# A change to a kernel

A Trainium2 kernel in Tile for eight cores. Each change is traced through the code before it is run; then its result is given, and at the end why.

## The inputs

From the reference program:

~~~python
D_MODEL = 1024
BATCH = 1
SEQ = 512
DEPTH = 2
CHUNK = 64
Q_BLOCK = 128
EPS = 1e-6
ML_HEADS = 4
ML_HD = 256
ML_W = ML_HEADS * ML_HD
ML_CONV = 4
GLA_HEADS = 4
GLA_DK = 64
GLA_DV = 128
GLA_WK = GLA_HEADS * GLA_DK
GLA_W = GLA_HEADS * GLA_DV
GLA_RANK = 16
GLA_TAU = 16.0
DSA_HEADS = 4
DSA_HD = 128
DSA_W = DSA_HEADS * DSA_HD
IDX_HEADS = 8
IDX_DIM = 64
TOPK_MAX = 256
REL_BUCKETS = 32
REL_MAX_DIST = 128
D_MIX = ML_W + GLA_W + DSA_W
COLUMN_LAYOUT = (
    ('ml_q', ML_W), ('ml_k', ML_W), ('ml_v', ML_W), ('ml_o', ML_W), ('ml_z', ML_W),
    ('ml_i', ML_HEADS), ('ml_f', ML_HEADS),
    ('gla_q', GLA_WK), ('gla_k', GLA_WK), ('gla_v', GLA_W), ('gla_a', GLA_RANK), ('gla_r', GLA_W),
    ('dsa_q', DSA_W), ('dsa_k', DSA_W), ('dsa_v', DSA_W), ('dsa_z', DSA_W),
    ('idx_q', IDX_HEADS * IDX_DIM), ('idx_k', IDX_DIM), ('idx_w', IDX_HEADS),
)
N_IN = sum(width for _, width in COLUMN_LAYOUT)
kernel_name = 'hybrid_mlstm_gla_dsa_block'
def setup_float32(seed: int = 0) -> dict:
    key = jax.random.key(0)
    ks = jax.random.split(key, 16)
    f32 = jnp.float32
    def nrm(k, shape, scale):
        return jax.random.normal(k, shape, f32) * scale
    x = nrm(ks[0], (BATCH, SEQ, D_MODEL), 1.0)
    norm_g = 1.0 + nrm(ks[1], (DEPTH, D_MODEL), 0.02)
    w_in = nrm(ks[2], (DEPTH, D_MODEL, N_IN), D_MODEL ** -0.5)
    ml_conv_w = nrm(ks[3], (DEPTH, ML_CONV, 2 * ML_W), ML_CONV ** -0.5)
    ml_conv_b = nrm(ks[4], (DEPTH, 2 * ML_W), 0.02)
    ml_b_i = nrm(ks[5], (DEPTH, ML_HEADS), 0.1)
    ml_b_f = jnp.linspace(3.0, 6.0, ML_HEADS, dtype=f32)[None, :] + nrm(ks[6], (DEPTH, ML_HEADS), 0.1)
    ml_norm_g = 1.0 + nrm(ks[7], (DEPTH, ML_W), 0.02)
    gla_w_a = nrm(ks[8], (DEPTH, GLA_RANK, GLA_WK), GLA_RANK ** -0.5)
    gla_b_a = nrm(ks[9], (DEPTH, GLA_WK), 0.02)
    gla_norm_g = 1.0 + nrm(ks[10], (DEPTH, GLA_W), 0.02)
    dsa_q_g = 1.0 + nrm(ks[11], (DEPTH, DSA_HD), 0.02)
    dsa_k_g = 1.0 + nrm(ks[12], (DEPTH, DSA_HD), 0.02)
    w_out = nrm(ks[13], (DEPTH, D_MIX, D_MODEL), D_MIX ** -0.5)
    rel_bias = nrm(ks[14], (REL_BUCKETS, DSA_HEADS), 0.2)
    return {'x': x, 'norm_g': norm_g, 'w_in': w_in, 'ml_conv_w': ml_conv_w, 'ml_conv_b': ml_conv_b,
            'ml_b_i': ml_b_i, 'ml_b_f': ml_b_f, 'ml_norm_g': ml_norm_g, 'gla_w_a': gla_w_a,
            'gla_b_a': gla_b_a, 'gla_norm_g': gla_norm_g, 'dsa_q_g': dsa_q_g, 'dsa_k_g': dsa_k_g,
            'w_out': w_out, 'rel_bias': rel_bias}
def setup_float32(seed=0):
    import zlib
    import numpy as np
    out = dict(_drawn_inputs(seed))
    spreads = {}
    factors = {'ml_conv_b': 7.647,
     'ml_b_i': 64.0,
     'ml_norm_g': 4.67,
     'gla_b_a': 8.0,
     'gla_norm_g': 7.009,
     'dsa_q_g': 8.0,
     'dsa_k_g': 8.0,
     'rel_bias': 19.316}
    for name, (base, spread) in spreads.items():
        noise = np.random.default_rng([zlib.crc32(name.encode()), seed]).standard_normal(out[name].shape)
        drawn = base * np.exp(spread * noise) if base else spread * noise
        out[name] = jnp.asarray(drawn.astype(out[name].dtype))
    for name, factor in factors.items():
        out[name] = (out[name] * factor).astype(out[name].dtype)
    return out
def setup_inputs():
    return {k: jnp.asarray(v).astype(jnp.bfloat16) for k, v in setup_float32(0).items()}
~~~

## The kernel

This version passes the check below. Parts that the changes do not touch are left out, as marked.

~~~python
import math
import numpy as np
import ml_dtypes
from concourse import mybir, bass
ACT = mybir.ActivationFunctionType
ALU = mybir.AluOpType
AX = mybir.AxisListType
bf = mybir.dt.bfloat16
f32 = mybir.dt.float32
EPS = 1e-6
G8 = [list(range(8))]
OFF = {}
# ... lines 13 to 18 left out
    OFF[_n] = _o
    _o += _w
ML = dict(q=0, k=256, v=512, o=768, z=1024, i=1280, f=1281, dk=1282, dv=1410)
GD = dict(iq=0, ik=512, iw=576, gq=584, gk=648, gv=712, gr=840, ga=968, dq=984, dz=1496)
# ... lines 23 to 53 left out
def kernel(tc, ins, outs):
    nc = tc.nc
    V, S, P, T, SY = nc.vector, nc.scalar, nc.gpsimd, nc.tensor, nc.sync
    pid = nc.partition_id()
    hd = pid % 4
# ... lines 59 to 61 left out
    c_idf = nc.inline_tensor(np.eye(128, dtype=np.float32), name="c_idf")
# ... lines 63 to 72 left out
    with tc.sbuf_pool(name="sb", bufs=1) as sp, tc.psum_pool(name="ps", bufs=1) as pp, tc.tile_pool(name="dr", bufs=1, space=bass.MemoryType.DRAM) as dp:
        def mm(shape=(128, 512)):
            return pp.tile(list(shape), f32, name="mm", tag="mm", bufs=4)
        def tp(shape=(128, 512)):
            return pp.tile(list(shape), bf, name="tp", tag="tp", bufs=2)
        def ac(shape=(128, 512)):
            return pp.tile(list(shape), f32, name="ac", tag="ac", bufs=2)
        def tpf(shape=(128, 512)):
            return pp.tile(list(shape), f32, name="tpf", tag="tp", bufs=2)
        pools = [sp]
        def st(shape, dt=f32, name=None, **kw):
            return pools[-1].tile(list(shape), dt, name=name, **kw)
        def keep(shape, dt=f32, name=None, **kw):
            return sp.tile(list(shape), dt, name=name, tag=name, **kw)
        def local(fn, nm, *a):
            with tc.sbuf_pool(name=nm, bufs=1, reuse_waits="tile") as q:
                pools.append(q)
                fn(*a)
                pools.pop()
        xs = st([128, 4, 1024], bf, "xs", tag="big")
        xv = ins["x"][0].rearrange("(n p) d -> p n d", p=128)
        idb = st([128, 128], bf, "idb")
# ... lines 95 to 122 stand in the diff
        P.memset(mhalf[:], -0.5)
        W = [st([128, 8, WCOLS], bf, f"W{l}") for l in range(2)]
        wo = [st([128, 16, 128], bf, f"wo{l}") for l in range(2)]
        ysA = st([128, 512], bf, "ysA")
        ysB = st([128, 512], bf, "ysB")
        kvs = st([128, 1024], bf, "kvs")
# ... lines 129 to 136 stand in the diff
            P.tensor_scalar(out, in_, 1.0 / n, EPS, ALU.mult, ALU.add)
            P.tensor_tensor(out=out, in0=out, in1=mhalf[: out.shape[0], : out.shape[1]], op=ALU.pow)
        rs = st([128, 4], f32, "rs")
        hrs = st([128, 4], f32, "hrs")
        rs2 = st([128, 4], f32, "rs2")
        rsh = st([128, 4], f32, "rsh")
# ... lines 143 to 193 stand in the diff
        def load(l, dst, src, n):
            wv = ins["w_in"][l].rearrange("(k p) c -> p k c", p=128)
            return W[l][:, :, dst:dst + n], wv[:, :, src]
        def ml_loads(l):
            def ld(nm):
                o, i = load(l, ML[nm], bass.ds(hd * 256 + OFF["ml_" + nm], 256), 256)
                SY.dma_start(out=o, in_=i)
            c = Ctx()
            for nm, col in (("dk", "dsa_k"), ("dv", "dsa_v")):
                o, i = load(l, ML[nm], bass.ds(hd * 128 + OFF[col], 128), 128)
# ... lines 204 to 222 stand in the diff
            SY.dma_start(out=c.g[:], in_=ins["ml_norm_g"][l][bass.ds(hd * 256, 256)].rearrange("(d p) -> p d", p=128))
            return c
        def gd_loads(l, c, part):
            def small(o, i):
                SY.dma_start(out=o, in_=i)
            def head(nm, col, n):
                o, i = load(l, GD[nm], bass.ds(hd * n + OFF[col], n), n)
# ... lines 230 to 252 left out
            else:
                for nm in ("z", "q"):
                    o, i = load(l, GD["d" + nm], slice(OFF["dsa_" + nm], OFF["dsa_" + nm] + 512), 512)
                    SY.dma_start(out=o, in_=i)
        def wo_loads(l):
            cs = bass.ds(pid * 128, 128)
            w = ins["w_out"][l]
            for a in range(2):
                SY.dma_start(out=wo[l][:, 8 * a:8 * a + 8, :], in_=w[1024 * a:1024 * a + 1024, cs].rearrange("(k p) c -> p k c", p=128))
        def proj(c, w, ct):
# ... lines 263 to 269 stand in the diff
        def ml1(l, c):
# ... lines 271 to 307 stand in the diff
            V.tensor_copy(biff[:], c.bif[:])
            c.gf = gf = st([128, 2], f32, "gf")
            V.tensor_copy(gf[:], c.g[:])
# ... lines 311 to 346 stand in the diff
                V.scalar_tensor_tensor(qk[:], th[:], 1.0, cv[:], ALU.add, ALU.mult)
                c.qk[ct] = qk
            def pa_(n):
                pa = mm()
                for k in range(8):
                    T.matmul(pa[:], lhsT=X[k][:, n * 128:(n + 1) * 128], rhs=w[:, k, 512:1024], start=k == 0, stop=k == 7)
                S.activation(c.vt[:, n, 0:256], pa[:, 0:256], ACT.Copy, scale=rs[:, n:n + 1])
                S.activation(c.to[:, n, :], pa[:, 256:512], ACT.Tanh, scale=hrs[:, n:n + 1])
# ... lines 355 to 361 left out
            def gate0():
                V.tensor_scalar(li[:], ifc[:, 0, :], biff[:, 0:1], None, ALU.add)
                V.tensor_scalar(xf[:], ifc[:, 1, :], biff[:, 1:2], None, ALU.add)
                S.activation(t1[:], xf[:], ACT.Abs)
                S.activation(t1[:], t1[:], ACT.Exp, scale=-1.0)
                S.activation(t1[:], t1[:], ACT.Ln, bias=1.0)
                lf = c.lf
                V.scalar_tensor_tensor(lf[:, 0:4], xf[:], 0.0, t1[:], ALU.min, ALU.subtract)
                V.tensor_copy(lf[:, 5:6], lf[:, 0:1])
                V.tensor_tensor(lf[:, 6:7], lf[:, 0:1], lf[:, 1:2], ALU.add)
                V.tensor_tensor(lf[:, 7:8], lf[:, 6:7], lf[:, 2:3], ALU.add)
            def gate1():
                lf = c.lf
                Fp = tpf((128, 4))
                T.matmul(Fp[:], lhsT=trif, rhs=lf[:, 0:4], start=True, stop=False)
                T.matmul(Fp[:], lhsT=onesf[:], rhs=lf[:, 4:8], start=False, stop=True)
                V.tensor_copy(Fs[:], Fp[:])
                V.tensor_tensor(a[:], li[:], Fs[:], ALU.subtract)
                V.tensor_copy(ab[:], a[:].unsqueeze(2).to_broadcast([128, 4, 128]))
            def gate2():
                Ap = tpf()
                for n in range(4):
                    T.matmul(Ap[:, n * 128:(n + 1) * 128], lhsT=ab[:, n, :], rhs=idf[:], start=True, stop=True)
                Mb = st([128, 4, 128], f32, "Mb")
                c.Mf = Mb[:].rearrange("p a b -> p (a b)")
                V.tensor_tensor_scan(c.Mf, Ap[:], zer[:].to_broadcast([128, 512]), 0.0, ALU.max, ALU.max)
                c.Md = st([128, 4, 128], f32, "Md")
                V.tensor_tensor(c.Md[:], Mb[:], mskf.unsqueeze(1).to_broadcast([128, 4, 128]), ALU.add)
                mx = st([128, 4, 128], f32, "mx")
                V.tensor_tensor(mx[:], Mb[:], idf[:].unsqueeze(1).to_broadcast([128, 4, 128]), ALU.mult)
                Mc = st([128, 4], f32, "Mc")
                V.tensor_reduce(Mc[:], mx[:], AX.X, ALU.add)
# ... lines 394 to 412 stand in the diff
            ml3(c)
        def ml_qk(c):
            c.Wt = []
            for i in range(4):
                n = 512 - 128 * i
                E = st([128, n], f32, f"E{i}", tag=f"E{i}")
                S.activation(E[:, 0:128], c.Md[:, i, :], ACT.Exp, scale=-1.0, bias=c.a[:, i:i + 1])
# ... lines 420 to 427 left out
        def ml3(c):
            Wt = c.Wt
            w4 = st([128, 4, 256], f32, "w4", tag="w4")
# ... lines 431 to 434 left out
            for n in range(4):
                ps = mm()
                for i in range(n + 1):
                    T.matmul(ps[:, 0:257], lhsT=Wt[i][:, 128 * (n - i):128 * (n - i) + 128], rhs=c.vt[:, i, 0:257], start=i == 0, stop=i == n)
# ... lines 439 to 455 stand in the diff
            V.tensor_scalar(ysB[:], pts[1][:], c.gf[:, 1:2], None, ALU.mult)
        def gd1(l, c):
# ... lines 458 to 478 stand in the diff
            S.activation(sgn[:], pw[:], ACT.Sign)
            dsg = st([128, 8, 128], bf, "dsg")
            V.tensor_tensor(dsg[:], idb[:].unsqueeze(1).to_broadcast([128, 8, 128]), sgn[:].unsqueeze(2).to_broadcast([128, 8, 128]), ALU.mult)
            iqT = st([128, 4, 128], bf, "iqT")
            for q2 in range(2):
                ps = mm((128, 256))
                for q in range(2):
                    for k in range(8):
# ... lines 487 to 492 stand in the diff
                pr = slice(64 * (h % 2), 64 * (h % 2) + 64)
                T.matmul(qs[h][:], lhsT=iqT[pr, h // 2, :], rhs=ikT[pr, :], start=True, stop=True)
                rh = st([128, 512], bf, "rh", tag="rh", bufs=4)
                if h % 2 == 0:
                    S.activation(rh[:], qs[h][:], ACT.Relu, scale=aiw[:, h:h + 1])
# ... lines 498 to 506 left out
            def vra(n, k0=0, k1=8):
                if k0 == 0:
                    vp[n] = tpf()
                for k in range(k0, k1):
                    T.matmul(vp[n][:, 0:272], lhsT=X[k][:, n * 128:(n + 1) * 128], rhs=w[:, k, GD["gv"]:GD["gv"] + 272], start=k == 0, stop=k == 7)
            def vra_out(n):
                ps = vp[n]
                S.activation(c.at[:, n, :], ps[:, 256:272], ACT.Copy, scale=rs[:, n:n + 1])
# ... lines 515 to 534 stand in the diff
            sm = st([128, 512], f32, "sm")
            q = st([128, 8], f32, "qst")
            V.scalar_tensor_tensor(sm[:], sc[:], 1.0, radm[:], ALU.mult, ALU.mult, accum_out=q[:, 0:1])
            sn = st([128, 512], f32, "sn")
            P.tensor_tensor(out=sn[:], in0=sm[:], in1=admT[:, 0:512], op=ALU.add)
# ... lines 540 to 546 left out
            V.scalar_tensor_tensor(q[:, 5:6], q[:, 4:5], rowc[:, 2:3], q[:, 1:2], ALU.mult, ALU.add)
            V.reciprocal(q[:, 7:8], q[:, 6:7])
            V.tensor_scalar(c.s[:], sn[:], q[:, 5:6], q[:, 7:8], ALU.add, ALU.mult)
        def bias_stores():
            SY.dma_start(out=scr[:].rearrange("(p f) -> p f", p=128), in_=bsb[:].rearrange("p a b -> p (a b)"))
            skew = scr[127:127 + 128 * 2559].rearrange("(p f) -> p f", f=2559)
            for h in range(4):
# ... lines 554 to 566 stand in the diff
            P.tensor_tensor(out=c.tr[:], in0=c.tr[:], in1=c.rr[:], op=ALU.mult)
            P.tensor_tensor(out=c.rr[:], in0=c.rr[:], in1=c.tr[:], op=ALU.add)
            pat = tp()
            for n in range(4):
                T.transpose(pat[0:16, n * 128:(n + 1) * 128], c.at[:, n, :], idb[:])
            aT = st([16, 512], bf, "aT")
            S.activation(aT[:], pat[0:16, :], ACT.Copy)
# ... lines 574 to 595 left out
            pq = mm()
# ... lines 597 to 646 left out
            V.tensor_tensor(qkI[:], pq[:].rearrange("p (a b) -> p a b", a=4), Ex[:], ALU.mult)
        def gd3(l, c, kvr):
            uu, pe_, gv, rr, smf, cc8, ju, qkI = c.uu, c.pe, c.gv, c.rr, c.smf, c.cc8, c.ju, c.qkI
            L = []
            def logits(h):
                ps = mm()
# ... lines 653 to 670 stand in the diff
            V.tensor_scalar(cc8[:, 2:3], cc8[:, 1:2], 7.0, None, ALU.min)
            j8 = st([128, 8], f32, "j8")
            V.scalar_tensor_tensor(j8[:], io8[:, 0:8], cc8[:, 2:3], m8[:], ALU.is_equal, ALU.mult, accum_out=cc8[:, 3:4])
            mneg = st([128, 512], bf, "mneg")
# ... lines 675 to 680 stand in the diff
            kBt = st([128, 4, 64], bf, "kBt")
            S.activation(kBt[:].rearrange("p a b -> p (a b)"), ptb[:, 0:256], ACT.Copy)
            sps = tpf()
            for n in range(3):
                T.matmul(sps[0:64, n * 128:(n + 1) * 128], lhsT=kBt[:, n, :], rhs=gv[:, n, :], start=True, stop=True)
# ... lines 686 to 692 stand in the diff
            yd = st([128, 4, 128], bf, "yd")
# ... lines 694 to 700 left out
            pts = {}
# ... lines 702 to 705 left out
            def trp(h):
                pts[h] = tp()
                for n in range(4):
                    T.transpose(pts[h][:, n * 128:(n + 1) * 128], Pm[h][:, n * 128:(n + 1) * 128], idb[:])
            def cpt(h):
                V.tensor_copy(PT[h][:], pts[h][:])
            def pv(h):
                for n in range(4):
# ... lines 714 to 728 stand in the diff
            cpt(0)
            for n in range(4):
                on = o[:, n * 128:(n + 1) * 128]
                T.matmul(on, lhsT=AT[:, n, :], rhs=gv[:, n, :], start=True, stop=n == 0)
                if n > 0:
                    T.matmul(on, lhsT=qkB[0:64, n, :], rhs=Sb[:, n - 1, :], start=False, stop=True)
# ... lines 735 to 757 left out
            for n in range(4):
                V.scalar_tensor_tensor(yg[:, n, :], o[:, n * 128:(n + 1) * 128], sso[:, n:n + 1], rr[:, n, :], ALU.mult, ALU.mult)
                T.transpose(pty[:, n * 128:(n + 1) * 128], yg[:, n, :], idb[:])
            S.activation(ysB[:], pty[:], ACT.Copy, scale=smf[:, 1:2])
        admT = st([128, 1024], bf, "admT")
        rowc = st([128, 4], f32, "rowc")
        io8 = st([128, 10], f32, "io8")
        gown = st([128, 1], bf, "gown")
# ... lines 766 to 772 stand in the diff
                if body is not None:
                    body()
                cc.wait_inc(cc.sems[0], inc, acquire=[dst[:]])
        def const_loads():
            SY.dma_start(out=trm[:], in_=c_tri[:, :])
            SY.dma_start(out=admT[:], in_=c_adm[bass.ds(hd * 128, 128), :])
            SY.dma_start(out=rowc[:], in_=c_row[bass.ds(hd * 128, 128), :])
            SY.dma_start(out=io8[:], in_=c_io[:, :])
# ... lines 781 to 788 left out
        for l in range(2):
            c = ctx[l][1]
            with tc.If(pid < 4) as cond:
                if l == 0:
                    ctx[0][0] = ml_loads(0)
                    const_loads()
                local(ml1, f"ml1_{l}", l, ctx[l][0])
# ... lines 796 to 805 stand in the diff
                    gd_loads(1, c, 2)
# ... lines 807 to 812 stand in the diff
                    if l == 0:
                        ctx[1][0] = ml_loads(1)
                    local(ml2, f"ml2_{l}", l, ctx[l][0])
                with cond.Else():
                    with tc.manual_schedule(engines=GE):
# ... lines 818 to 828 left out
            yA = st([128, 8, 512], bf, "yA", tag="yA")
            yB = st([128, 8, 512], bf, "yB", tag="yB")
            with tc.collective(replica_groups=G8, shared_outs=[yA[:], yB[:]], sems=2) as cc:
                pat_ = "R p f -> S p R f"
                ia = cc.remote_dma_broadcast_einops(yA[:], ysA[:], remote_sem=cc.sems[0], repeat=pat_)
                ib = cc.remote_dma_broadcast_einops(yB[:], ysB[:], remote_sem=cc.sems[1], repeat=pat_)
                cc.wait_inc(cc.sems[0], ia, acquire=[yA[:]])
# ... lines 836 to 841 stand in the diff
                    gd_loads(1, ctx[1][1], 1)
                wo_loads(1)
                ps = mm()
                for h in range(4):
                    T.matmul(ps[:], lhsT=wo[0][:, 2 * h, :], rhs=yA[:, h, :], start=h == 0, stop=False)
                    T.matmul(ps[:], lhsT=wo[0][:, 12 + h, :], rhs=yA[:, 4:8, h * 128:(h + 1) * 128], start=False, stop=False)
# ... lines 848 to 854 left out
                sq = st([128, 512], bf, "sq")
# ... lines 856 to 867 left out
                X = [rxx[:, k, 0:512] for k in range(8)]
                Xall = rxx[:, :, 0:512]
            else:
                pq = [mm((128, 256)) for _ in range(2)]
                for n in range(4):
                    o = pq[n // 2][:, (n % 2) * 128:(n % 2) * 128 + 128]
                    sl = slice(n * 128, (n + 1) * 128)
                    if n % 2 == 0:
                        T.matmul(pq[n // 2][:], lhsT=zerb[:, 0:128], rhs=onesb[:, 0:256], start=True, stop=False)
                    for h in range(4):
                        T.matmul(o, lhsT=yA[:, h, sl], rhs=wo[1][:, 2 * h, :], start=False, stop=False)
                        T.matmul(o, lhsT=yA[:, 4 + n, h * 128:(h + 1) * 128], rhs=wo[1][:, 12 + h, :], start=False, stop=False)
                    T.matmul(o, lhsT=x1[:, sl], rhs=idf[:], start=False, stop=False)
# ... lines 881 to 898 stand in the diff
                        )
        region.__exit__(None, None, None)
~~~

## The check

Each version is built for the chip and then run in the instruction-level simulator with its race detector on. The run must end, and the outputs must be finite and agree with the reference within bounds. A version can fail by a data race, a semaphore race, a deadlock, NaN or inf, wrong values, a read of memory that it has not written, or a refusal by the build. The simulator fills memory that was never written with NaN and refuses most reads of bytes that still belong to an earlier tile. Tile gives a tile its slot at its first write; tiles of one tag take their slots in the order in which the code first writes them, while other ready work may be reordered; a deadlock over slots is found when the kernel is built. The race detector takes semaphore waits and drains, with what follows from them, as order. Queue order serves between TensorE's matmuls and transposes, except in the row-tile case below; on another engine it does not order a compute instruction's write after an earlier compute instruction's read, whatever the distance. It also counts as data races, when nothing orders them, two engines on one PSUM bank and 32-partition quadrant, reads included; two matmuls from different row tiles of one tiling mode into one bank and quadrant; and two Pool instructions in which different Q7 cores both read or both write the same 16 partitions, the cores being counted from each operand's start partition. A wait on an engine's compute instruction covers its earlier compute instructions. Most reads of SBUF or PSUM bytes last written under another tensor's name are refused, padding included.

## Change 1, to the kernel above

~~~diff
--- before.py
+++ after.py
@@ -95,28 +95,27 @@
         S.dma_start(out=idb[:], in_=c_idb[:, :])
         for n in range(4):
             SY.dma_start(out=xs[:, n, :], in_=xv[:, n, :])
+        zer = st([128, 1], f32, "zer")
+        V.memset(zer[:], 0.0)
+        biasT = st([128, 4, 512], bf, "biasT")
+        V.memset(biasT[:, 0, :], 0.0)
+        scra = st([128, 1], f32, "scra")
+        S.activation(scra[:], zer[:], ACT.Tanh)
         ohs = st([32, 640], bf, "ohs")
         rbs = st([32, 4], bf, "rbs")
+        g0 = st([128, 8], bf, "g0")
+        idf = st([128, 128], f32, "idf")
+        S.dma_start(out=g0[:], in_=ins["norm_g"][0].rearrange("(k p) -> p k", p=128))
         S.dma_start(out=ohs[:], in_=c_oh[:, bass.ds(384 - hd * 128, 640)])
         S.dma_start(out=rbs[:], in_=ins["rel_bias"][:, :])
-        g0 = st([128, 8], bf, "g0")
-        S.dma_start(out=g0[:], in_=ins["norm_g"][0].rearrange("(k p) -> p k", p=128))
-        idf = st([128, 128], f32, "idf")
-        S.dma_start(out=idf[:], in_=c_idf[:, :])
         trm = st([128, 256], f32, "trm")
         trif, mskf = trm[:, 0:128], trm[:, 128:256]
-        biasT = st([128, 4, 512], bf, "biasT")
-        V.memset(biasT[:, 0, :], 0.0)
-        zer = st([128, 1], f32, "zer")
-        V.memset(zer[:], 0.0)
-        scra = st([128, 1], f32, "scra")
-        S.activation(scra[:], zer[:], ACT.Tanh)
         onesf = st([128, 128], f32, "onesf")
         V.memset(onesf[:], 1.0)
         onesb = st([1, 512], bf, "onesb")
-        V.memset(onesb[:], 1.0)
+        P.memset(onesb[:], 1.0)
         zerb = st([1, 128], bf, "zerb")
-        V.memset(zerb[:], 0.0)
+        P.memset(zerb[:], 0.0)
         onecol = st([128, 1], bf, "onecol")
         V.memset(onecol[:], 1.0)
         mhalf = st([128, 4], f32, "mhalf")
@@ -129,8 +128,9 @@
         P.memset(kvs[:], 0.0)
         scr = dp.tile([128 * 2560], bf, name="scr")
         g0f = st([128, 8], f32, "g0f")
-        def warm_pe(k):
-            ps = mm()
+        def warm_pe(k, ps=None):
+            if ps is None:
+                ps = mm()
             for _ in range(k):
                 T.matmul(ps[:], lhsT=biasT[:, 0, 0:128], rhs=biasT[:, 0, :], start=True, stop=True)
         def rsq(out, in_, n):
@@ -143,51 +143,51 @@
         rbc = st([128, 512], f32, "rbc")
         PE = mybir.EngineType.PE
         POOL = mybir.EngineType.Pool
+        def rs_vec():
+            V.tensor_scalar(hrs[:], rs[:], 0.5, None, ALU.mult)
+            V.tensor_tensor(rs2[:], rs[:], rs[:], ALU.mult)
+            V.tensor_scalar(rsh[:], rs2[:], 0.5, None, ALU.mult)
         def rs_small(l):
             if l == 1:
                 V.tensor_reduce(ss[:], rxx_[0][:, :, 512:520].rearrange("p r (a t) -> p t r a", a=2), AX.XY, ALU.add)
-            rsq(rs[:], ss[:], 1024.0)
-            V.tensor_scalar(hrs[:], rs[:], 0.5, None, ALU.mult)
-            V.tensor_tensor(rs2[:], rs[:], rs[:], ALU.mult)
-            V.tensor_scalar(rsh[:], rs2[:], 0.5, None, ALU.mult)
+                rsq(rs[:], ss[:], 1024.0)
+                rs_vec()
         def rs_spread(ps):
             rb4 = st([128, 4, 128], f32, "rb4")
             V.tensor_copy(rb4[:], rs[:].unsqueeze(2).to_broadcast([128, 4, 128]))
             for n in range(4):
                 T.matmul(ps[:, n * 128:(n + 1) * 128], lhsT=rb4[:, n, :], rhs=idf[:], start=True, stop=True)
-        PRE = tc.manual_schedule(engines={PE, mybir.EngineType.DVE, mybir.EngineType.Activation})
-        PRE.__enter__()
-        warm_pe(6)
         rb128 = st([32, 4, 128], bf, "rb128")
-        V.tensor_copy(rb128[:], rbs[:].unsqueeze(2).to_broadcast([32, 4, 128]))
         bsb = st([128, 4, 640], bf, "bsb", tag="yB")
         ss = st([128, 4], f32, "ss")
         sqj = st([128, 1024], bf, "sqj", tag="yA")
+        sqd = st([128, 1024], bf, "sqd", tag="tr")
+        xg0 = st([128, 8, 512], bf, "xg0", tag="X")
+        PRE = tc.manual_schedule(engines={PE, mybir.EngineType.DVE, mybir.EngineType.Activation})
+        PRE.__enter__()
+        wps = ac()
+        warm_pe(5, wps)
         def sq(n):
             S.activation(sqj[:], xs[:, n, :], ACT.Square, accum_out=ss[:, n:n + 1])
-        pr = ac()
-        for h in range(4):
-            ps = mm()
-            T.matmul(ps[:], lhsT=rb128[:, h, :], rhs=ohs[:, 0:512], start=True, stop=True)
-            S.activation(bsb[:, h, 0:512], ps[:], ACT.Copy)
-            T.matmul(pr[:, h * 128:(h + 1) * 128], lhsT=rb128[:, h, :], rhs=ohs[:, 512:640], start=True, stop=True)
-        S.activation(bsb[:, :, 512:640], pr[:].rearrange("p (a b) -> p a b", a=4), ACT.Copy)
-        V.tensor_copy(g0f[:], g0[:])
-        sq(0)
-        xg0 = st([128, 8, 512], bf, "xg0", tag="X")
-        pts = [pp.tile([128, 512], bf, name="xt", tag=tg, bufs=nb) for tg, nb in (("mm", 4),) * 4 + (("tp", 2),) * 2 + (("ac", 2),) * 2]
+        pts = [pp.tile([128, 2, 512], bf, name="xt", tag="mm", bufs=4) for _ in range(4)]
         for n in range(4):
             for k in range(8):
-                T.transpose(pts[k][:, n * 128:(n + 1) * 128], xs[:, n, k * 128:(k + 1) * 128], idb[:])
+                T.transpose(pts[k // 2][:, k % 2, n * 128:(n + 1) * 128], xs[:, n, k * 128:(k + 1) * 128], idb[:])
+            if n < 3:
+                warm_pe(2, wps)
+        sq(0)
+        sq(1)
+        V.tensor_copy(g0f[:], g0[:])
+        V.scalar_tensor_tensor(sqd[:], xs[:, 2, :], 1.0, xs[:, 2, :], ALU.mult, ALU.mult, accum_out=ss[:, 2:3])
+        sq(3)
         for k in range(8):
             if k % 3 == 1:
-                S.activation(xg0[:, k, :], pts[k][:], ACT.Copy, scale=g0f[:, k:k + 1])
+                S.activation(xg0[:, k, :], pts[k // 2][:, k % 2, :], ACT.Copy, scale=g0f[:, k:k + 1])
             else:
-                V.tensor_scalar(xg0[:, k, :], pts[k][:], g0f[:, k:k + 1], None, ALU.mult)
-        sq(1)
-        sq(2)
-        sqd = st([128, 1024], bf, "sqd", tag="tr")
-        V.scalar_tensor_tensor(sqd[:], xs[:, 3, :], 1.0, xs[:, 3, :], ALU.mult, ALU.mult, accum_out=ss[:, 3:4])
+                V.tensor_scalar(xg0[:, k, :], pts[k // 2][:, k % 2, :], g0f[:, k:k + 1], None, ALU.mult)
+        warm_pe(6, wps)
+        rsq(rs[:], ss[:], 1024.0)
+        rs_vec()
         PRE.__exit__(None, None, None)
         X = [xg0[:, k, :] for k in range(8)]
         Xall = xg0[:, :, :]
@@ -204,19 +204,21 @@
                 SY.dma_start(out=o, in_=i)
             c.cw = st([128, 4, 4], bf, f"cw{l}")
             c.cb = st([128, 4], bf, f"cb{l}")
-            ld("k")
+            if l == 0:
+                SY.dma_start(out=idf[:], in_=c_idf[:, :])
+            for m in ("i", "f"):
+                o, i = load(l, ML[m], bass.ds(hd + OFF["ml_" + m], 1), 1)
+                SY.dma_start(out=o, in_=i)
+            ld("z")
             for a in range(2):
                 SY.dma_start(out=c.cb[:, 2 * a:2 * a + 2], in_=ins["ml_conv_b"][l][bass.ds(hd * 256 + a * 1024, 256)].rearrange("(d p) -> p d", p=128))
                 for d in range(2):
                     SY.dma_start(out=c.cw[:, a * 2 + d, :], in_=ins["ml_conv_w"][l][:, bass.ds(hd * 256 + a * 1024 + d * 128, 128)].rearrange("j p -> p j"))
-            ld("q")
-            ld("z")
-            for m in ("i", "f"):
-                o, i = load(l, ML[m], bass.ds(hd + OFF["ml_" + m], 1), 1)
-                SY.dma_start(out=o, in_=i)
             c.bif = st([128, 2], bf, f"bif{l}")
             SY.dma_start(out=c.bif[:, 0:1], in_=ins["ml_b_i"][l:l + 1, bass.ds(hd, 1)].partition_broadcast(128))
             SY.dma_start(out=c.bif[:, 1:2], in_=ins["ml_b_f"][l:l + 1, bass.ds(hd, 1)].partition_broadcast(128))
+            ld("k")
+            ld("q")
             for nm in ("v", "o"):
                 ld(nm)
             c.g = st([128, 2], bf, f"mlg{l}")
@@ -263,7 +265,7 @@
             ps = mm()
             for k in range(8):
                 T.matmul(ps[:], lhsT=w[:, k, ct * 128:(ct + 1) * 128], rhs=X[k], start=k == 0, stop=k == 7)
-            pre = keep([128, 515], bf, f"pre{ct}")
+            pre = st([128, 515], bf, f"pre{ct}")
             V.memset(pre[:, 0:3], 0.0)
             V.tensor_tensor(pre[:, 3:515], ps[:], rbc[:], ALU.mult)
             c.pres[ct] = pre
@@ -271,37 +273,47 @@
             w = W[l]
             c.pres = {}
             rs_small(l)
+            c.zz = keep([128, 4, 256], f32, "zz")
+            c.ifc = keep([128, 2, 4], f32, "ifc")
+            c.dg = keep([128, 16, 128], bf, "dg")
+            cwf = st([128, 16], f32, f"cwf{l}")
+            P.tensor_copy(cwf[:], c.cw[:].rearrange("p a j -> p (a j)"))
             kf = st([128, 4, 128], f32, "kf")
             ssk = st([128, 4], f32, "ssk")
             jk = st([128, 128], bf, "jk")
             for n in range(4):
-                if n % 2 == 0:
-                    pkv = ac()
-                ps = pkv[:, (n % 2) * 256:(n % 2) * 256 + 256]
+                ps = mm((128, 256))
                 for k in range(8):
-                    T.matmul(ps, lhsT=X[k][:, n * 128:(n + 1) * 128], rhs=w[:, k, ML["dk"]:ML["dk"] + 256], start=k == 0, stop=k == 7)
+                    T.matmul(ps[:], lhsT=X[k][:, n * 128:(n + 1) * 128], rhs=w[:, k, ML["dk"]:ML["dk"] + 256], start=k == 0, stop=k == 7)
                 S.activation(jk[:], ps[:, 0:128], ACT.Square, scale=rs[:, n:n + 1], accum_out=ssk[:, n:n + 1])
                 S.activation(kf[:, n, :], ps[:, 0:128], ACT.Copy, scale=rs[:, n:n + 1])
-                S.activation(kvs[:, 512 + n * 128:640 + n * 128], ps[:, 128:256], ACT.Copy, scale=rs[:, n:n + 1])
+                V.tensor_scalar(kvs[:, 512 + n * 128:640 + n * 128], ps[:, 128:256], rs[:, n:n + 1], None, ALU.mult)
             rsq(ssk[:], ssk[:], 128.0)
             kn = st([128, 4, 128], bf, "kn")
             P.tensor_tensor(out=kn[:], in0=kf[:], in1=ssk[:].unsqueeze(2).to_broadcast([128, 4, 128]), op=ALU.mult)
-            pr = mm()
+            for a in range(16):
+                P.tensor_scalar(c.dg[:, a, :], idb[:], cwf[:, a:a + 1], None, ALU.mult)
+            def pb_(n):
+                pb = mm()
+                for k in range(8):
+                    T.matmul(pb[:, 0:258], lhsT=X[k][:, n * 128:(n + 1) * 128], rhs=w[:, k, 1024:1282], start=k == 0, stop=k == 7)
+                V.tensor_scalar(c.ifc[:, :, n], pb[:, 256:258], rs[:, n:n + 1], None, ALU.mult)
+                tz = st([128, 256], f32, "tz", tag="tz", bufs=2)
+                S.activation(tz[:], pb[:, 0:256], ACT.Tanh, scale=hrs[:, n:n + 1])
+                V.scalar_tensor_tensor(c.zz[:, n, :], tz[:], 1.0, pb[:, 0:256], ALU.add, ALU.mult)
+            pr = ac()
             rs_spread(pr)
             S.activation(rbc[:], pr[:], ACT.Copy)
-            proj(c, w, 2)
-            proj(c, w, 3)
+            pb_(0)
+            pb_(1)
+            pb_(2)
             pt = tp()
             for n in range(4):
                 T.transpose(pt[:, n * 128:(n + 1) * 128], kn[:, n, :], idb[:])
             S.activation(kvs[:, 0:512], pt[:], ACT.Copy)
+            pb_(3)
         def ml2(l, c):
             w = W[l]
-            cwf = st([128, 16], f32, f"cwf{l}")
-            V.tensor_copy(cwf[:], c.cw[:].rearrange("p a j -> p (a j)"))
-            dg = st([128, 8, 128], bf, "dg")
-            for a in range(8):
-                V.tensor_scalar(dg[:, a, :], idb[:], cwf[:, a:a + 1], None, ALU.mult)
             cbf = st([128, 4], f32, f"cbf{l}")
             V.tensor_copy(cbf[:], c.cb[:])
             biff = st([128, 2], f32, "biff")
@@ -311,36 +323,19 @@
             c.vt = st([128, 4, 258], bf, "vt")
             V.memset(c.vt[:, :, 256:258], 1.0)
             c.to = st([128, 4, 256], f32, "to")
-            c.zz = st([128, 4, 256], f32, "zz")
             c.lf = st([128, 8], f32, "lf")
             V.memset(c.lf[:, 4:5], 0.0)
-            ifc = st([128, 2, 4], f32, "ifc")
+            ifc = c.ifc
             c.qk = [None] * 4
-            def pb_(n):
-                pb = mm()
-                for k in range(8):
-                    T.matmul(pb[:, 0:258], lhsT=X[k][:, n * 128:(n + 1) * 128], rhs=w[:, k, 1024:1282], start=k == 0, stop=k == 7)
-                V.tensor_scalar(ifc[:, :, n], pb[:, 256:258], rs[:, n:n + 1], None, ALU.mult)
-                tz = st([128, 256], f32, "tz", tag="tz", bufs=2)
-                S.activation(tz[:], pb[:, 0:256], ACT.Tanh, scale=hrs[:, n:n + 1])
-                V.scalar_tensor_tensor(c.zz[:, n, :], tz[:], 1.0, pb[:, 0:256], ALU.add, ALU.mult)
             def conv_pe(ct):
                 cp = ac()
                 for j in range(4):
-                    T.matmul(cp[:], lhsT=dg[:, ct * 4 + j, :], rhs=c.pres[ct][:, j:j + 512], start=j == 0, stop=j == 3)
+                    T.matmul(cp[:], lhsT=c.dg[:, ct * 4 + j, :], rhs=c.pres[ct][:, j:j + 512], start=j == 0, stop=j == 3)
                 cv = st([128, 512], f32, "cvp", tag="cv", bufs=2)
-                S.activation(cv[:], cp[:], ACT.Identity, bias=cbf[:, ct:ct + 1])
-                th = st([128, 512], f32, "th", tag="th", bufs=2)
-                S.activation(th[:], cv[:], ACT.Tanh, scale=0.5)
-                qk = st([128, 512], bf, f"qk{ct}")
-                V.scalar_tensor_tensor(qk[:], th[:], 1.0, cv[:], ALU.add, ALU.mult)
-                c.qk[ct] = qk
-            def conv(ct):
-                pre = c.pres[ct]
-                cv = st([128, 512], f32, "cv", tag="cv", bufs=2)
-                V.tensor_scalar(cv[:], pre[:, 0:512], cwf[:, ct * 4:ct * 4 + 1], cbf[:, ct:ct + 1], ALU.mult, ALU.add)
-                for j in range(1, 4):
-                    V.scalar_tensor_tensor(cv[:], pre[:, j:j + 512], cwf[:, ct * 4 + j:ct * 4 + j + 1], cv[:], ALU.mult, ALU.add)
+                if ct % 2 == 0:
+                    S.activation(cv[:], cp[:], ACT.Identity, bias=cbf[:, ct:ct + 1])
+                else:
+                    V.tensor_scalar(cv[:], cp[:], cbf[:, ct:ct + 1], None, ALU.add)
                 th = st([128, 512], f32, "th", tag="th", bufs=2)
                 S.activation(th[:], cv[:], ACT.Tanh, scale=0.5)
                 qk = st([128, 512], bf, f"qk{ct}")
@@ -394,19 +389,19 @@
                 V.tensor_tensor(Mc[:], Mc[:], Fs[:], ALU.add)
                 c.fl = st([128, 4], f32, "fl")
                 S.activation(c.fl[:], Mc[:], ACT.Exp, scale=-1.0)
+            gate0()
+            proj(c, w, 2)
+            proj(c, w, 3)
+            gate1()
             proj(c, w, 0)
+            conv_pe(2)
+            gate2()
             proj(c, w, 1)
-            conv(2)
-            for n in range(4):
-                pb_(n)
-            gate0()
-            conv(3)
+            conv_pe(3)
+            pa_(0)
             conv_pe(0)
-            pa_(0)
+            pa_(1)
             conv_pe(1)
-            gate1()
-            pa_(1)
-            gate2()
             pa_(2)
             ml_qk(c)
             pa_(3)
@@ -439,17 +434,21 @@
                 V.tensor_copy(den[:, n:n + 1], ps[:, 256:257])
                 V.scalar_tensor_tensor(w4[:, n, :], c.to[:, n, :], 1.0, ps[:, 0:256], ALU.add, ALU.mult)
                 S.activation(junk[:], w4[:, n, :], ACT.Square, accum_out=ssr[:, n:n + 1])
+                P.tensor_tensor(out=c.zz[:, n, :], in0=c.zz[:, n, :], in1=w4[:, n, :], op=ALU.mult)
             t2 = st([128, 4], f32, "t2", tag="t2")
             V.scalar_tensor_tensor(fl[:], den[:], -1.0, fl[:], ALU.mult, ALU.max)
             V.tensor_tensor(den[:], den[:], fl[:], ALU.max)
             V.scalar_tensor_tensor(den[:], den[:], 4.0 * EPS, den[:], ALU.mult, ALU.mult)
             V.scalar_tensor_tensor(t2[:], ssr[:], 1.0 / 256.0, den[:], ALU.mult, ALU.add)
             P.tensor_tensor(out=t2[:], in0=t2[:], in1=mhalf[:], op=ALU.pow)
-            V.tensor_tensor(t2[:], t2[:], hrs[:], ALU.mult)
+            P.tensor_tensor(out=t2[:], in0=t2[:], in1=hrs[:], op=ALU.mult)
             yb = st([128, 4, 256], bf, "yb", tag="yb")
             pts = [tp(), tp()]
             for n in range(4):
-                V.scalar_tensor_tensor(yb[:, n, :], w4[:, n, :], t2[:, n:n + 1], c.zz[:, n, :], ALU.mult, ALU.mult)
+                if n % 2 == 0:
+                    V.tensor_scalar(yb[:, n, :], c.zz[:, n, :], t2[:, n:n + 1], None, ALU.mult)
+                else:
+                    S.activation(yb[:, n, :], c.zz[:, n, :], ACT.Copy, scale=t2[:, n:n + 1])
                 for d in range(2):
                     T.transpose(pts[d][:, n * 128:(n + 1) * 128], yb[:, n, d * 128:(d + 1) * 128], idb[:])
             S.activation(ysA[:], pts[0][:], ACT.Copy, scale=c.gf[:, 0:1])
@@ -458,21 +457,31 @@
             w = W[l]
             c.xo = keep([128, 8, 128], bf, "xo")
             ikk = st([128, 8, 128], bf, "ikk")
-            for a in range(2):
-                V.tensor_copy(ikk[:, :, a * 64:(a + 1) * 64], w[:, :, GD["ik"]:GD["ik"] + 64])
+            rs_small(l)
+            P.tensor_copy(ikk[:, :, 0:64], w[:, :, GD["ik"]:GD["ik"] + 64])
+            V.tensor_copy(ikk[:, :, 64:128], w[:, :, GD["ik"]:GD["ik"] + 64])
+            V.tensor_copy(c.xo[:], Xall[:, :, bass.ds(hd * 128, 128)])
+            c.ro = keep([128, 2], f32, "ro")
+            V.tensor_copy(c.ro[:, 0:1], rs[:, bass.ds(hd, 1)])
+            V.tensor_copy(c.ro[:, 1:2], hrs[:, bass.ds(hd, 1)])
+            rb4 = st([128, 4, 128], f32, "rb4")
+            V.tensor_copy(rb4[:], rs[:].unsqueeze(2).to_broadcast([128, 4, 128]))
+            if l == 0:
+                br = ac()
+                for h in range(4):
+                    ps = (tpf, tpf, ac, mm)[h]()
+                    T.matmul(ps[:], lhsT=rb128[:, h, :], rhs=ohs[:, 0:512], start=True, stop=True)
+                    S.activation(bsb[:, h, 0:512], ps[:], ACT.Copy)
+                    T.matmul(br[:, h * 128:(h + 1) * 128], lhsT=rb128[:, h, :], rhs=ohs[:, 512:640], start=True, stop=True)
+                S.activation(bsb[:, :, 512:640], br[:].rearrange("p (a b) -> p a b", a=4), ACT.Copy)
             ps = mm()
             for k in range(8):
                 T.matmul(ps[:], lhsT=ikk[:, k, :], rhs=X[k], start=k == 0, stop=k == 7)
-            V.tensor_copy(c.xo[:], Xall[:, :, bass.ds(hd * 128, 128)])
             ikT = st([128, 512], bf, "ikT")
-            S.activation(ikT[:], ps[:], ACT.Copy)
+            V.tensor_copy(ikT[:], ps[:])
             pw = ac((128, 8))
             for k in range(8):
                 T.matmul(pw[:], lhsT=c.xo[:, k, :], rhs=w[:, k, GD["iw"]:GD["iw"] + 8], start=k == 0, stop=k == 7)
-            rs_small(l)
-            c.ro = keep([128, 2], f32, "ro")
-            V.tensor_copy(c.ro[:, 0:1], rs[:, bass.ds(hd, 1)])
-            V.tensor_copy(c.ro[:, 1:2], hrs[:, bass.ds(hd, 1)])
             aiw = st([128, 8], f32, "aiw")
             sgn = st([128, 8], bf, "sgn")
             S.activation(aiw[:], pw[:], ACT.Abs)
@@ -487,6 +496,11 @@
                         o = GD["iq"] + (q2 * 2 + q) * 128
                         T.matmul(ps[:, q * 128:(q + 1) * 128], lhsT=w[:, k, o:o + 128], rhs=c.xo[:, k, :], start=k == 0, stop=k == 7)
                 S.activation(iqT[:, 2 * q2:2 * q2 + 2, :].rearrange("p a b -> p (a b)"), ps[:], ACT.Copy)
+            pr = ac()
+            for n in range(4):
+                T.matmul(pr[:, n * 128:(n + 1) * 128], lhsT=rb4[:, n, :], rhs=idf[:], start=True, stop=True)
+            radm = st([128, 512], f32, "radm")
+            V.tensor_tensor(radm[:], pr[:], admT[:, 512:1024], ALU.mult)
             qs, rhs_, vp = {}, {}, {}
             def score(h):
                 qs[h] = mm()
@@ -515,20 +529,19 @@
                 S.activation(c.gv[:, n, :], ps[:, 0:128], ACT.Copy, scale=rs2[:, n:n + 1])
                 S.activation(c.tr[:, n, :], ps[:, 128:256], ACT.Tanh, scale=hrs[:, n:n + 1])
                 S.activation(c.rr[:, n, :], ps[:, 128:256], ACT.Copy)
-            pr = ac()
-            rb4 = st([128, 4, 128], f32, "rb4")
-            V.tensor_copy(rb4[:], rs[:].unsqueeze(2).to_broadcast([128, 4, 128]))
             for h in range(3):
                 score(h)
-            for n in range(4):
-                T.matmul(pr[:, n * 128:(n + 1) * 128], lhsT=rb4[:, n, :], rhs=idf[:], start=True, stop=True)
             sc = ac()
-            radm = st([128, 512], f32, "radm")
             for h in range(8):
                 accum(h)
                 if h + 3 < 8:
                     score(h + 3)
-            V.tensor_tensor(radm[:], pr[:], admT[:, 512:1024], ALU.mult)
+            c.smf = smf = keep([128, 4], f32, "smf")
+            c.gqk = gqk = keep([128, 1], f32, "gqk")
+            c.nba = nba = keep([128, 1], f32, "nba")
+            P.tensor_copy(smf[:], c.small[:])
+            P.tensor_scalar(gqk[:], smf[:, 2:3], smf[:, 3:4], 128.0 ** -0.5, ALU.mult, ALU.mult)
+            P.tensor_scalar(nba[:], smf[:, 0:1], -1.0, None, ALU.mult)
             for n in range(4):
                 vra(n)
                 vra_out(n)
@@ -554,13 +567,7 @@
                 SY.dma_start(out=biasT[:, h, :], in_=skew[:, h * 640:h * 640 + 512])
         def gd2(l, c):
             w = W[l]
-            smf = keep([128, 4], f32, "smf")
-            P.tensor_copy(smf[:], c.small[:])
-            gqk = st([128, 1], f32, "gqk")
-            P.tensor_scalar(gqk[:], smf[:, 2:3], smf[:, 3:4], 128.0 ** -0.5, ALU.mult, ALU.mult)
-            nba = st([128, 1], f32, "nba")
-            P.tensor_scalar(nba[:], smf[:, 0:1], -1.0, None, ALU.mult)
-            c.smf = smf
+            smf, gqk, nba = c.smf, c.gqk, c.nba
             s = c.s
             c.uu = uu = keep([128, 512], f32, "uu")
             P.tensor_scalar(uu[:], s[:], -1.0, 2.0 ** NR + 1.0, ALU.mult, ALU.add)
@@ -653,18 +660,15 @@
                 L.append(ps)
                 T.matmul(ps[:], lhsT=c.qT[:, h, :], rhs=kvr[:, h, 0:512], start=True, stop=False)
                 T.matmul(ps[:], lhsT=idb[:], rhs=biasT[:, h, :], start=False, stop=False)
-            logits(0)
+            for h in range(3):
+                logits(h)
             pk = tpf()
             T.matmul(pk[0:64, :], lhsT=idb[64:128, 64:128], rhs=qkI[64:128, :, :], start=True, stop=True)
             qkB = st([128, 4, 128], bf, "qkB")
             P.tensor_tensor(out=qkB[:], in0=qkI[:], in1=pe_[:, 0, :].unsqueeze(2).to_broadcast([128, 4, 128]), op=ALU.mult)
             kI = st([64, 4, 128], bf, "kI")
             S.activation(kI[:].rearrange("p a b -> p (a b)"), pk[0:64, :], ACT.Copy)
-            for h in range(1, 4):
-                logits(h)
-            A = ac()
-            for n in range(4):
-                T.matmul(A[:, n * 128:(n + 1) * 128], lhsT=kI[:, n, :], rhs=qkI[0:64, n, :], start=True, stop=True)
+            logits(3)
             V.tensor_scalar(cc8[:, 1:2], cc8[:, 0:1], 128.0, 0.0, ALU.subtract, ALU.max)
             m8 = st([128, 8], f32, "m8")
             V.max(m8[:], ju[:])
@@ -675,6 +679,9 @@
             V.tensor_scalar(mneg[:], uu[:], cc8[:, 3:4], NEG, ALU.is_gt, ALU.mult)
             for h in range(4):
                 T.matmul(L[h][:], lhsT=idb[:], rhs=mneg[:], start=False, stop=True)
+            A = ac()
+            for n in range(4):
+                T.matmul(A[:, n * 128:(n + 1) * 128], lhsT=kI[:, n, :], rhs=qkI[0:64, n, :], start=True, stop=True)
             ptb = tp()
             for n in range(4):
                 T.transpose(ptb[:, n * 64:(n + 1) * 64], qkB[64:128, n, :], idb[64:128, 64:128])
@@ -686,7 +693,7 @@
             Sf = st([64, 3, 128], f32, "Sf")
             S.activation(Sf[:].rearrange("p a b -> p (a b)"), sps[0:64, 0:384], ACT.Copy)
             AT = st([128, 4, 128], bf, "AT")
-            V.tensor_tensor(AT[:], A[:].rearrange("p (a b) -> p a b", a=4), trif.unsqueeze(1).to_broadcast([128, 4, 128]), ALU.mult)
+            ATop = lambda: V.tensor_tensor(AT[:], A[:].rearrange("p (a b) -> p a b", a=4), trif.unsqueeze(1).to_broadcast([128, 4, 128]), ALU.mult)
             nmx = st([128, 4], f32, "nmx")
             smx = st([128, 4], f32, "smx")
             cf = st([128, 4], f32, "cf")
@@ -714,15 +721,18 @@
                     T.matmul(po[:, h * 128:(h + 1) * 128], lhsT=PT[h][:, n * 128:(n + 1) * 128], rhs=kvr[:, h, 512 + n * 128:640 + n * 128], start=n == 0, stop=n == 3)
             def sqo(n):
                 S.activation(jg[:], o[:, n * 128:(n + 1) * 128], ACT.Square, scale=rs[:, n:n + 1], accum_out=sso[:, n:n + 1])
+            Sb = st([64, 3, 128], bf, "Sb")
+            Sx = st([64, 128], f32, "Sx")
+            for n in (1, 2):
+                P.tensor_scalar(Sx[:], Sf[:, n - 1, :], pe_[0:64, 1, n:n + 1], None, ALU.mult)
+                P.tensor_tensor(out=Sf[:, n, :], in0=Sf[:, n, :], in1=Sx[:], op=ALU.add)
+            P.tensor_copy(Sb[:], Sf[:])
             mx(0)
             ex(0)
+            ATop()
             mx(1)
             ex(1)
-            V.scalar_tensor_tensor(Sf[:, 1, :], Sf[:, 0, :], pe_[0:64, 1, 1:2], Sf[:, 1, :], ALU.mult, ALU.add)
             mx(2)
-            V.scalar_tensor_tensor(Sf[:, 2, :], Sf[:, 1, :], pe_[0:64, 1, 2:3], Sf[:, 2, :], ALU.mult, ALU.add)
-            Sb = st([64, 3, 128], bf, "Sb")
-            S.activation(Sb[:].rearrange("p a b -> p (a b)"), Sf[:].rearrange("p a b -> p (a b)"), ACT.Copy)
             trp(0)
             ex(2)
             mx(3)
@@ -766,7 +776,8 @@
         gownf = st([128, 1], f32, "gownf")
         x1 = st([128, 512], f32, "x1")
         xsl = st([128, 4, 128], bf, "xsl")
-        V.tensor_copy(xsl[:], xs[:, :, bass.ds(pid * 128, 128)])
+        P.tensor_copy(xsl[:], xs[:, :, bass.ds(pid * 128, 128)])
+        P.tensor_copy(rb128[:], rbs[:].unsqueeze(2).to_broadcast([32, 4, 128]))
         def gather(dst, src, body=None):
             with tc.collective(replica_groups=G8, shared_outs=[dst[:]], sems=1) as cc:
                 inc = cc.remote_dma_broadcast_einops(dst[:], src, remote_sem=cc.sems[0], repeat="R p f -> S p R f")
@@ -796,10 +807,10 @@
             with cond.Else():
                 if l == 0:
                     gd_loads(0, c, 0)
+                    SY.dma_start(out=idf[:], in_=c_idf[:, :])
+                    const_loads()
                     gd_loads(0, c, 1)
-                    const_loads()
                     gd_loads(0, c, 2)
-                    bias_stores()
                     gd_loads(0, c, 3)
                 else:
                     after(rxx_[0])
@@ -807,6 +818,8 @@
                     gd_loads(1, c, 3)
                 with tc.manual_schedule(engines=GE):
                     local(gd1, f"gd1_{l}", l, c)
+                if l == 0:
+                    bias_stores()
             kvr = st([128, 8, 1024], bf, "kvr", tag="big")
             def second():
                 with tc.If(pid < 4) as cond:
@@ -836,6 +849,7 @@
                 cc.wait_inc(cc.sems[1], ib, acquire=[yB[:]])
             if l == 0:
                 V.tensor_copy(gownf[:], gown[:])
+            warm_pe(12)
             if l == 0:
                 with tc.If(pid >= 4):
                     after(yB)
@@ -881,18 +895,24 @@
                 warm_pe(4)
                 ob = st([128, 512], bf, "ob")
                 fo = st([128, 4, 8, 128], bf, "fo", tag="big")
+                fin = [st([128, 8, 256], bf, f"fin{q}", tag=("yA", "yB")[q]) for q in range(2)]
+                with tc.collective(replica_groups=G8, shared_outs=[fin[0][:], fin[1][:]], sems=2) as cc:
+                    incs = []
+                    for q in range(2):
+                        for n in (2 * q, 2 * q + 1):
+                            o = pq[q][:, (n % 2) * 128:(n % 2) * 128 + 128]
+                            sl = slice(n * 128, (n + 1) * 128)
+                            for h in range(4):
+                                T.matmul(o, lhsT=yB[:, h, sl], rhs=wo[1][:, 2 * h + 1, :], start=False, stop=False)
+                                T.matmul(o, lhsT=yB[:, 4 + h, sl], rhs=wo[1][:, 8 + h, :], start=False, stop=h == 3 and n % 2 == 1)
+                        V.tensor_copy(ob[:, q * 256:(q + 1) * 256], pq[q][:])
+                    for q in range(2):
+                        incs.append(cc.remote_dma_broadcast_einops(fin[q][:], ob[:, q * 256:(q + 1) * 256], remote_sem=cc.sems[q], repeat="R p f -> S p R f"))
+                    for q in range(2):
+                        cc.wait_inc(cc.sems[q], incs[q], acquire=[fin[q][:]])
                 for q in range(2):
                     for n in (2 * q, 2 * q + 1):
-                        o = pq[q][:, (n % 2) * 128:(n % 2) * 128 + 128]
-                        sl = slice(n * 128, (n + 1) * 128)
-                        for h in range(4):
-                            T.matmul(o, lhsT=yB[:, h, sl], rhs=wo[1][:, 2 * h + 1, :], start=False, stop=False)
-                            T.matmul(o, lhsT=yB[:, 4 + h, sl], rhs=wo[1][:, 8 + h, :], start=False, stop=h == 3 and n % 2 == 1)
-                    V.tensor_copy(ob[:, q * 256:(q + 1) * 256], pq[q][:])
-                    fin = st([128, 8, 256], bf, f"fin{q}", tag=("yA", "yB")[q])
-                    gather(fin, ob[:, q * 256:(q + 1) * 256])
-                    for n in (2 * q, 2 * q + 1):
-                        V.tensor_copy(fo[:, n], fin[:, :, (n % 2) * 128:(n % 2) * 128 + 128])
+                        V.tensor_copy(fo[:, n], fin[q][:, :, (n % 2) * 128:(n % 2) * 128 + 128])
                         (SY if n % 2 == 0 else S).dma_start(
                             out=outs[0][0, n * 128:(n + 1) * 128, :],
                             in_=fo[:, n].rearrange("p r c -> p (r c)"),
~~~

### Trace

**1. The diff, in order.**
- Prologue: `zer`, `biasT`, `scra` move up; the `idf` DMA leaves; `onesb` and `zerb` memsets go to Pool.
- `warm_pe` may take a given PSUM tile.
- `rs_vec` is split out, and `rs_small(0)` does nothing; `rsq` for layer 0 runs in PRE.
- PRE: `wps = ac()`; four `xt` tiles [128,2,512] bf on tag `mm`; the bias matmuls leave.
- `ml_loads`: `idf` load for l == 0, new order of loads.
- `proj`: `pre` moves from `keep` to the local pool.
- `ml1`/`ml2`: `zz`, `ifc`, `dg` (16 diagonals) kept; `pb_` goes to `ml1`, `proj(2)` and `proj(3)` to `ml2`; `conv` is removed.
- `ml3`: `zz` is multiplied by `w4` on Pool; `yb` comes from V or S.
- `gd1`: bias matmuls into `bsb`, early `rs_small`, early `pr`/`radm`, and `smf`/`gqk`/`nba`.
- `gd3`: order of `logits`, `A`, `AT`; the state recurrence goes to Pool.
- `xsl` and `rb128` on Pool; `idf` load in the Else; `bias_stores` after `gd1`; `warm_pe(12)`.
- End: both `fin` tiles in one collective with two semaphores.

**2. PRE and PSUM slots.** An `xt` tile is 2·512·2 = 2048 bytes per partition, one bank. Four fill the `mm` tag, `wps` takes one `ac` slot. Transposes: n=0,k=0 goes to tile 0 half 0 columns 0:128; n=2,k=5 to tile 2 half 1 columns 256:384; n=3,k=7 to tile 3 half 1 columns 384:512. Each run starts on a word boundary and has even length, so pairs land at their own addresses as the Trainium skill's PSUM page requires. A transpose clears written bits of the bank but overwrites, so half 0 keeps its data when half 1 is written.

Do two engines meet in one bank? k=0 is read by V and k=1 by S, both from `pts[0]`; k=3 by V and k=2 by V; k=7 by S and k=6 by V. The PSUM page counts even two reads as a collision. Both reads are of one tile, and Tile orders any same-bank pair of engines inside a tensor; `manual_schedule` fixes the order but leaves dependencies tracked. That pair is ordered.

**3. Layer-0 norm.** Who fills `ss`? `sq(0)`, `sq(1)`, `sq(3)` write columns 0, 1, 3, and the V instruction with `accum_out=ss[:, 2:3]` writes column 2, squaring `xs[:, 2, :]`. All four stand before `rsq(rs[:], ss[:], 1024.0)`. `mhalf` was set by `P.memset(mhalf[:], -0.5)`. `rs_vec` then gives `hrs`, `rs2`, `rsh`. At l = 1 the reduce, `rsq` and `rs_vec` all sit under `if l == 1`, in both branches' functions.

**4. `idf`.** Its unconditional load is gone. Which cores load it? Cores 0 to 3 in `ml_loads(0)`, by `if l == 0: SY.dma_start(out=idf[:], ...)`; cores 4 to 7 in the Else at `l == 0`. The first printed reads are `rs_spread` in `ml1` and the `rb4` matmuls in `gd1`, both afterwards. `trm` and `admT` come through `const_loads` in both branches too. Both paths write before reading.

**5. mLSTM half.** `pb_` reads `w[:, k, 1024:1282]`: z at 1024 to 1279, i at 1280, f at 1281. All three are loaded in `ml_loads`. `hrs` exists. The tile `mm` holds 512 columns and 258 are written.

`cwf` is made from `c.cw` on Pool; index a = ct·4 + j, so a=0 is ct 0, j 0; a=9 is ct 2, j 1; a=15 is ct 3, j 3. `conv_pe` uses `c.dg[:, ct * 4 + j, :]`, matching. Weights are bf16 already, so diagonals in bf lose nothing. `cwf` lives in `ml1`'s pool; does `ml2` still name it? The copy, the old `dg` loop and `conv` are all deleted, and the visible `ml2` uses only `cbf`, `biff`, `gf`. No stale use remains in print.

`pre` is written in `ml2` by `proj` and read there by `conv_pe`; orders are 2, 3, then 0, then 1, each before its own convolution, and `ml_qk` follows `conv_pe(1)`. `rbc` is written in `ml1`. `gate0` runs first and needs `ifc = c.ifc`, complete after `pb_(3)`. `gate1` and `gate2` precede `ml_qk`.

**6. `ml3` algebra.** Before: `yb = w4 * t2 * zz`. Now Pool puts zz·w4 into `c.zz[:, n, :]`, and V (n = 0, 2) or S (n = 1, 3) scales by `t2[:, n:n+1]`. Same product. Pool touches SBUF only, every operand starts at partition 0, so each Q7 core keeps its own 16 partitions.

**7. `gd1`.** Tag `ac`: `br` is first written at h=0, the h=2 tile second, then `pw`, `pr`, `sc`. Could a manual order starve one? `br` ends at the copy into `bsb[:, :, 512:640]` and the h=2 tile at its own copy, both before `pw`; `pw` ends at `Sign` and `pr` at `radm`, both before `sc`. Tag `tp` holds h=0 and h=1, drained before `vra`. No cycle.

`rb128` is written by Pool before the loop, from `rbs`; `ohs` was loaded at the start. `bsb` gets 512 + 128 columns for four heads, and `bias_stores` reads it afterwards. `scr` is then written and read through tracked DRAM accesses, and `biasT` is filled before `gd3`. `smf`, `gqk`, `nba` are `keep` tiles set from `c.small`; where `c.small` is loaded is left out.

**8. `gd3`.** Four `logits` tiles fill `mm`; `logits(3)` needs the fourth slot, freed once `pq` was read for `qkI` in `gd2`. Recurrence: n=1 gives Sf1 += Sf0·p1; n=2 gives Sf2 += Sf1·p2, the same as before. `Sx` is rewritten at n=2 after n=1's read, on one Pool queue; queue order does not settle that, Tile's tracked write-after-read does. `ATop()` runs well before the `AT` matmuls. The `ac` uses of `po` and `o` are in left-out lines; `A` is drained after `ex(0)`, so its slot frees without needing later work.

**9. `warm_pe(12)`.** It reads `biasT[:, 0]`, zeros on cores 0 to 3 and bias on 4 to 7, always written. Its `mm` tile is never read, so it frees at once.

**10. Final collective.** `fin[1]` shares tag `yB`, one slot, with the `yB` that the body's matmuls read: `lhsT=yB[:, h, sl]`. Can a peer write into this core's `yB` early, or does opening the collective need a slot that only the body frees? `fin[1]` is a shared output, so its readiness has to follow the release of `yB`, which follows the matmuls of q=0 and q=1. Those depend on `wo`, `yB` and `pq`, not on the readiness; they are on PE and may proceed. The broadcasts are written after both matmul groups. So the chain is matmul, release, ready, broadcast, wait, with no edge back. How the collective emits its readiness is not printed, so this rests on shared outputs being tracked as accesses of their tile.

Semaphores: each broadcast has its own `cc.sems[q]`, each wait its own increment and `acquire`, as in the yA/yB collective. `ob` halves are distinct columns, both copied before the sends. `fo` reads `fin[q]` after the waits. Output rows n=0..3 match.

**11. Weighing.** SBUF growth is small: about 8 KiB more kept against about 4 KiB of `pre` and the old local `dg` given up. No printed line gives a fault. The riskiest access is `fin[1]` over `yB`; it is closed by slot release gating readiness. The forecast is a pass, with a slot deadlock or a race there as the main residual risk.

Verdict before the run: it passes the check (chance of passing: 73 in 100).

### Result

The version passed the check.

## Why change 1 passed

A near version read memory that it had not written, or went out of bounds:

~~~text
concourse.bass_interp.WorkerFailure: Worker process crashed during simulation: 5 (exit code 1), 6 (exit code 1), 7 (exit code 1), 8 (exit code 1)
Worker 5 raised RuntimeError: Attempt to read data for sbuf tensor bsb_156 (id: 35) accessed memory that's uninitialized
(The other workers' errors are in this exception's `raised`, and on stderr.)
~~~

From that version to this one:

~~~diff
--- before.py
+++ after.py
@@ -813,5 +813,4 @@
                     gd_loads(0, c, 2)
                     gd_loads(0, c, 3)
-                    bias_stores()
                 else:
                     after(rxx_[0])
@@ -820,4 +819,6 @@
                 with tc.manual_schedule(engines=GE):
                     local(gd1, f"gd1_{l}", l, c)
+                if l == 0:
+                    bias_stores()
             kvr = st([128, 8, 1024], bf, "kvr", tag="big")
             def second():
~~~

The place where the near version broke is `bsb`. In the kernel before the change the PRE block filled it with `S.activation(bsb[:, h, 0:512], ps[:], ACT.Copy)` on every core, so `bias_stores()` among the loads came after its writer. The change moves those matmuls and copies into `gd1` under `if l == 0:`, so the only printed writer of `bsb` now runs in the Else arm.

The version keeps order by calling `bias_stores()` under `if l == 0:` after `local(gd1, f"gd1_{l}", l, c)`. Its DMA `in_=bsb[:]...` then follows the copies into columns 0:512 and 512:640 of all four heads, and Tile can track the read after the write.

The near version differs only in that call: it stood after `gd_loads(0, c, 3)`, ahead of `gd1`. A read traced before any writer has nothing to wait for, and the message says so: `bsb_156` "accessed memory that's uninitialized". Workers 5 to 8 failed; likely they are cores 4 to 7, which take the Else arm.

The rule is the check's own: a version can fail by a read of memory that it has not written; Tile orders conflicting accesses as the code writes them and cannot supply a writer that comes later. The message names the tensor but not the reading instruction; the differing lines leave only this DMA.

On a chip. No chip run of this version is shown, and a pass in the simulator leaves that open.

The trace in hindsight. Step 7 decided it: "`bsb` gets 512 + 128 columns for four heads, and `bias_stores` reads it afterwards", which is the order the near version breaks, though the closing step ranked another place as riskiest.

The pass settles, for the simulator, the slot question of step 10 about `fin[1]` and `yB`, and the `ac` and `tp` slot orders of steps 7 and 8. Step 10 leaned on a guess about how readiness is emitted, and says so. Steps 7 and 8 rested on left-out lines for `c.small`, `po` and `o`; the space estimate in step 11 was never a full total.

To carry over. When a change moves the code that fills a buffer to a later function or into one arm, find every reader of that buffer and check that it is still written after the new writer in the code.
